# A change to a kernel

A Trainium2 kernel in Tile for eight cores. Each change is traced through the code before it is run; then its result is given, and at the end why.

## The inputs

From the reference program:

~~~python
D_MODEL = 1024
BATCH = 1
SEQ = 512
DEPTH = 2
CHUNK = 64
MEM_LEN = 256
POOL_GROUPS = 4
POOL_WINDOWS = (2, 4, 8, 16)
POOL_WIDTH = D_MODEL // 2
POOL_GC = POOL_WIDTH // POOL_GROUPS
N_HEADS = 8
HEAD_DIM = 64
ATTN_WIDTH = N_HEADS * HEAD_DIM
IDX_HEADS = 8
IDX_DIM = 64
TOPK_MAX = 256
Q_BLOCK = 128
ATTN_SCALE = HEAD_DIM ** -0.5
IDX_W_SCALE = (IDX_DIM ** -0.5) * (IDX_HEADS ** -0.5)
MEM_HEADS = 4
MEM_HEAD_DIM = 128
MEM_WIDTH = MEM_HEADS * MEM_HEAD_DIM
MEM_SCALE = MEM_HEAD_DIM ** -0.5
N_BRANCH = 3
REL_BUCKETS = 32
REL_MAX_DIST = 1024
EPS = 1e-6
NEG = -1e30
IN_SPLITS = (POOL_WIDTH, POOL_WIDTH,
             ATTN_WIDTH, ATTN_WIDTH, ATTN_WIDTH, ATTN_WIDTH,
             IDX_HEADS * IDX_DIM, IDX_DIM, IDX_HEADS,
             MEM_WIDTH, MEM_WIDTH,
             N_BRANCH * D_MODEL)
IN_COLS = sum(IN_SPLITS)
kernel_name = "hybrid_pool_dsa_mem_gated_trunk"
_drawn_inputs = setup_float32
def setup_float32(seed: int = 0) -> dict:
    key = jax.random.key(0)
    ks = jax.random.split(key, 14)
    f32 = jnp.float32
    nrm = lambda k, shape, scale: jax.random.normal(k, shape, f32) * scale
    return {
        "x": nrm(ks[0], (BATCH, SEQ, D_MODEL), 1.0),
        "mem": nrm(ks[1], (BATCH, MEM_LEN, D_MODEL), 1.0),
        "norm_g": 1.0 + nrm(ks[2], (DEPTH, D_MODEL), 0.02),
        "w_in": nrm(ks[3], (DEPTH, D_MODEL, IN_COLS), D_MODEL ** -0.5),
        "pool_w": nrm(ks[4], (DEPTH, POOL_GROUPS, POOL_GC, POOL_GC), POOL_GC ** -0.5),
        "pool_scale": 1.0 + nrm(ks[5], (DEPTH, POOL_WIDTH), 0.02),
        "mem_norm_g": 1.0 + nrm(ks[6], (DEPTH, D_MODEL), 0.02),
        "w_mem_kv": nrm(ks[7], (DEPTH, D_MODEL, 2 * MEM_WIDTH), D_MODEL ** -0.5),
        "w_branch": nrm(ks[8], (DEPTH, N_BRANCH, POOL_WIDTH, D_MODEL), POOL_WIDTH ** -0.5),
        "w_out": nrm(ks[9], (DEPTH, D_MODEL, D_MODEL), D_MODEL ** -0.5),
        "rel_bias": nrm(ks[10], (REL_BUCKETS, N_HEADS), 0.5),
        "final_g": 1.0 + nrm(ks[11], (D_MODEL,), 0.02),
    }
def setup_float32(seed=0):
    import zlib
    import numpy as np
    out = dict(_drawn_inputs(seed))
    spreads = {}
    factors = {'norm_g': 3.569, 'pool_scale': 6.372, 'mem_norm_g': 8.0, 'final_g': 2.829}
    for name, (base, spread) in spreads.items():
        noise = np.random.default_rng([zlib.crc32(name.encode()), seed]).standard_normal(out[name].shape)
        drawn = base * np.exp(spread * noise) if base else spread * noise
        out[name] = __import__('jax').numpy.asarray(drawn.astype(out[name].dtype))
    for name, factor in factors.items():
        out[name] = (out[name] * factor).astype(out[name].dtype)
    return out
def setup_inputs():
    return {k: jnp.asarray(v).astype(jnp.bfloat16) for k, v in setup_float32(0).items()}
~~~

## The kernel

This version passes the check below. Parts that the changes do not touch are left out, as marked.

~~~python
import math
from contextlib import ExitStack
import ml_dtypes
import numpy as np
import concourse.bass as bass
from concourse import mybir
AF = mybir.ActivationFunctionType
ALU = mybir.AluOpType
AX = mybir.AxisListType
BF = mybir.dt.bfloat16
FH = mybir.dt.float16
F32 = mybir.dt.float32
# ... lines 13 to 15 left out
EPS = 1e-6
# ... lines 17 to 20 left out
def input_shard_spec():
    return {
        "x": (None, ALL, None),
        "pool_w": (None, PAIR, None, None),
        "pool_scale": (None, PAIR),
# ... lines 26 to 35 left out
def _constants():
# ... lines 37 to 40 left out
    adm_row = np.zeros((8, 512), np.float32)
    bands = np.zeros((8, 128, 3, 64), np.float32)
    for c in range(8):
        b = _rel_bucket(u - 63 - 64 * c)
        onehot[c, b, u] = 1.0
        key = np.arange(512)
        adm_row[c] = np.where(key < 64 * (c + 1), 0.0, NEG)
        adm_idx[c] = np.where(key < 64 * (c + 1), -key * 1e-30, NEG).reshape(2, 256)
        w, half = WINDOWS[c // 2], c % 2
        cols = np.concatenate([half * 32 + np.arange(32), 64 + half * 32 + np.arange(32)])
        src = np.arange(128)[:, None]
        dst = cols[None, :]
        inside = (src <= dst) & (src > dst - w)
        eye = (src == dst).astype(np.float32)
        bands[c, :, 0] = inside / np.minimum(dst + 1, w) - eye
        bands[c, :, 1] = inside / w - eye
        bands[c, :, 2] = ((src - 128) > dst - w) / w
    i128 = np.eye(128, dtype=np.float32)
    i64 = np.eye(64, dtype=np.float32)
    rev = np.kron(np.eye(2), i64[::-1]).astype(np.float32)
    dup = np.zeros((128, 2, 128), np.float32)
    dup[:64, 0, :64] = dup[:64, 0, 64:] = i64
    dup[64:, 1, :64] = dup[64:, 1, 64:] = i64
    i2 = np.concatenate([i64, i64], 0)
    cbf = np.concatenate([i128, rev, dup.reshape(128, 256)], 1).astype(bf)
    cfh = np.concatenate([i128, i2], 1).astype(np.float16)
    return (
        onehot.astype(bf),
        adm_idx,
        adm_row.astype(bf),
        bands.astype(np.float16),
        cbf,
        cfh,
        dup.reshape(128, 256),
    )
def kernel(tc, ins, outs):
    nc = tc.nc
    pe, dve, act, pool, sp = nc.tensor, nc.vector, nc.scalar, nc.gpsimd, nc.sync
    x, mem, w_in = ins["x"], ins["mem"], ins["w_in"]
    out = outs[0]
    onehot_c, admidx_c, admrow_c, bands_c, cbf_c, cfh_c, dup32_c = [nc.inline_tensor(a, n) for a, n in zip(
# ... lines 82 to 87 stand in the diff
        wk = es.enter_context(tc.sbuf_pool(name="wk", bufs=1))
        tm = es.enter_context(tc.sbuf_pool(name="tm", bufs=2))
        pl = es.enter_context(tc.psum_pool(name="pl", bufs=4))
        pm = es.enter_context(tc.psum_pool(name="pm", bufs=4))
        def mm_ps(shape, dt=F32):
            return pm.tile(shape, dt, name="mm", tag="mm")
        pid = sp.partition_id()
        pair = pid // 2
        half_a = act.partition_id() % 2
        half_p = pool.partition_id() % 2
        L2 = range(2)
        ik_all = [cst.tile([128, 8, 64], FH, name=f"ik_all{l}") for l in L2]
        h_all = [cst.tile([128, 8, 8, 64], FH, name=f"h_all{l}") for l in L2]
        kv_all = [cst.tile([128, 8, 2, 256], FH, name=f"kv_all{l}") for l in L2]
        qz_all = [cst.tile([128, 8, 2, 32], FH, name=f"qz_all{l}") for l in L2]
        g_all = [cst.tile([128, 8, 3, 64], FH, name=f"g_all{l}") for l in L2]
        yy_all = [cst.tile([128, 8, 2, 32], FH, name=f"yy_all{l}") for l in L2]
        o_all = cst.tile([128, 8, 512], BF, name="o_all")
        shared = [t[:] for l in L2 for t in (ik_all[l], h_all[l], kv_all[l], qz_all[l], g_all[l], yy_all[l])] + [o_all[:]]
        cc = es.enter_context(tc.collective(replica_groups=GROUPS, shared_outs=shared, sems=13))
        sems = list(cc.sems)
        def send(dst, src, a2a=False, pat=None):
            s = sems.pop(0)
# ... lines 111 to 146 stand in the diff
                load_w(l, n, 128, pair * 128 + c)
        def load_tp(l):
            for n, c in (("mq", C_MQ), ("mz", C_MZ), ("pu", C_PU), ("pz", C_PZ)):
                load_w(l, n, 128, pair * 128 + c)
            load_w(l, "g", 384, pid * 384 + C_G)
# ... lines 152 to 225 stand in the diff
        pool.memset(qbd[:], 0.0)
        bias = cst.tile([128, 4, 512], BF, name="bias")
        def setup_bias():
            tps = mm_ps([8, 512])
# ... lines 230 to 235 stand in the diff
            sp.dma_start(out=tscr[:, :], in_=tsb[:])
            for t in range(4):
                braw = wk.tile([128, 512], BF, name="braw")
                for h2 in range(2):
                    src = bass.AP(tscr, (2 * t + h2) * 576, [[1, 64], [1, 512]])
                    sp.dma_start(out=braw[64 * h2:64 * h2 + 64, :], in_=src)
                pool.tensor_tensor(bias[:, t, :], braw[:], admr[:], op=ALU.add)
        memT = cst.tile([128, 8, 256], FH, name="memT")
        def setup_mem():
            mrs = cst.tile([128, 2], F32, name="mrs")
            for b in range(2):
                junk = wk.tile([128, 1024], BF, name="junk", tag="tmp")
                act.activation(junk[:], mem_sb[:, b, :], AF.Square, accum_out=mrs[:, b:b + 1])
            mms = cst.tile([128, 2], F32, name="mms")
            dve.tensor_scalar(mms[:], mrs[:], 1.0 / 1024, EPS, ALU.mult, ALU.add)
            mrr = cst.tile([128, 2], F32, name="mrr")
            pool.tensor_tensor(mrr[:], mms[:], mhalf[:, 0:2], op=ALU.pow)
            dg = cst.tile([128, 2, 128], F32, name="mdg")
            memn = wk.tile([128, 2, 1024], FH, name="memn", tag="R")
            for b in range(2):
                act.activation(memn[:, b, :], mem_sb[:, b, :], AF.Copy, scale=mrr[:, b:b + 1])
            for k4 in range(4):
                ps = pm.tile([128, 2, 256], FH, name="mtp", tag="mm")
                for kk in range(2):
                    for b in range(2):
                        k = 2 * k4 + kk
                        pe.transpose(ps[:, kk, 128 * b:128 * b + 128], memn[:, b, 128 * k:128 * k + 128], ident_h)
                act.copy(memT[:, 2 * k4:2 * k4 + 2, :], ps[:])
        def mem_kv(l):
            mg = wk.tile([128, 8, 256], FH, name="memg")
            for k in range(8):
                pool.tensor_scalar(mg[:, k, :], memT[:, k, :], g32[:, 3 + l, k:k + 1], None, ALU.mult)
            w = W[l]["mkv"]
            ps = mm_ps([128, 256])
            for k in range(8):
                pe.matmul(ps[:], w[:, k, 0, :], mg[:, k, :], start=k == 0, stop=k == 7)
            mk = wk.tile([128, 256], FH, name=f"mk{l}")
            act.copy(mk[:], ps[:])
            mv = wk.tile([128, 2, 128], FH, name=f"mv{l}")
            ps = mm_ps([128, 2, 128])
            for b in range(2):
                for k in range(8):
                    pe.matmul(ps[:, b, :], mg[:, k, 128 * b:128 * b + 128], w[:, k, 1, :], start=k == 0, stop=k == 7)
            act.copy(mv[:], ps[:])
            return mk, mv
        MKV = [None, None]
        def silu2(ps, nm):
            th = tm.tile([128, 256], F32, name="th")
            act.activation(th[:], ps, AF.Tanh, scale=0.5)
            zc = tm.tile([128, 256], F32, name="zc")
            act.copy(zc[:], ps)
            pool.tensor_scalar(th[:], th[:], 1.0, 0.5, ALU.add, ALU.mult)
            r = wk.tile([128, 256], FH, name=nm)
            pool.tensor_tensor(r[:], th[:], zc[:], op=ALU.mult)
# ... lines 290 to 296 stand in the diff
                for k in range(8):
                    pe.matmul(ikp[64 * hf:64 * hf + 64, :], wi[:, k, 512:576], h[:, k, :], start=k == 0, stop=k == 7, tile_position=(0, 64 * hf))
            ik_own = wk.tile([128, 64], FH, name="ik_own")
            act.copy(ik_own[:], ikp[:])
            send(ik_all[l][:], ik_own[:], pat="R p f -> S p R f")
            send(h_all[l][:], h[:], pat="R p k f -> S p R k f")
            iqp = mm_ps([128, 4, 64])
            for t in range(4):
                for k in range(8):
                    pe.matmul(iqp[:, t, :], wi[:, k, 128 * t:128 * t + 128], h[:, k, :], start=k == 0, stop=k == 7)
            act.mul(iqbd[0:64, :, 0:64], iqp[0:64, :, :], 0.125)
            dve.tensor_scalar(iqbd[64:128, :, 64:128], iqp[64:128, :, :], 0.125, None, ALU.mult)
            iwp = mm_ps([128, 8])
            for hf in range(2):
                for k in range(8):
                    pe.matmul(iwp[64 * hf:64 * hf + 64, :], h[:, k, :], wi[:, k, 576:584], start=k == 0, stop=k == 7, tile_position=(0, 64 * hf))
            iws = tm.tile([128, 4], F32, name="iws")
            for hf in range(2):
                dve.tensor_copy(iws[64 * hf:64 * hf + 64, :], iwp[64 * hf:64 * hf + 64, hf::2])
            D = wk.tile([128, 4, 64], FH, name="D")
            dve.tensor_tensor(D[:], i2.unsqueeze(1).broadcast_to([128, 4, 64]), iws[:].unsqueeze(2).broadcast_to([128, 4, 64]), op=ALU.mult)
            R = wk.tile([128, 4, 512], FH, name="R", tag="R")
            for t in range(4):
                sp_ = pl.tile([128, 512], F32, name="lg", tag="lg")
                pe.matmul(sp_[:], iqbd[:, t, :], ik_all[l][:], start=True, stop=True)
                if t % 2 == 0:
                    act.activation(R[:, t, :], sp_[:], AF.Relu)
                else:
                    dve.tensor_scalar(R[:, t, :], sp_[:], 0.0, None, ALU.max)
            sps = mm_ps([128, 256])
            for hf in range(2):
                for t in range(4):
                    pe.matmul(sps[64 * hf:64 * hf + 64, :], D[:, t, :], R[:, t, 256 * hf:256 * hf + 256], start=t == 0, stop=t == 3, tile_position=(0, 64 * hf))
            S = wk.tile([128, 256], F32, name="S")
            dve.tensor_tensor(S[:], sps[:], am[:], op=ALU.add)
            top = wk.tile([128, 128], F32, name="top")
            cur = S
            for r in range(16):
                dve.max(top[:, 8 * r:8 * r + 8], cur[:])
                if r < 15:
# ... lines 337 to 342 stand in the diff
            ta = tm.tile([128, 128], F32, name="ta")
            act.copy(ta[:], tps[:, 0, :])
            tb = tm.tile([128, 128], F32, name="tb")
            dve.tensor_tensor(tb[:], ta[:], tps[:, 1, :], op=ALU.max)
            thr = tm.tile([128, 1], F32, name="thr")
# ... lines 348 to 475 stand in the diff
                sm = tm.tile([128, 1], F32, name="sm")
                act.activation(P[:], lg[:], AF.Exp, bias=ng[:], accum_out=sm[:])
                ri = tm.tile([128, 1], F32, name="ri")
                dve.reciprocal(ri[:], sm[:])
# ... lines 480 to 513 stand in the diff
            for k in range(4):
                pe.transpose(ps[64 * j:64 * j + 64, k, :], o[:, 4 * j + k, :], ident_h, tile_position=(0, 64 * j))
        act.copy(orow[:, 0:256], ps[:].rearrange("p k f -> p (k f)")[:, 0:256])
        dve.tensor_copy(orow[:, 256:512], ps[:].rearrange("p k f -> p (k f)")[:, 256:512])
        send(o_all[:], orow[:], pat="R p f -> S p R f")
        for r in range(8):
            for j in range(2):
                (sp if j else act).dma_start(out=out[0, 64 * r:64 * r + 64, 512 * j:512 * j + 512], in_=o_all[64 * j:64 * j + 64, r, :])
~~~

## The check

Each version is built for the chip and then run in the instruction-level simulator with its race detector on. The run must end, and the outputs must be finite and agree with the reference within bounds. A version can fail by a data race, a semaphore race, a deadlock, NaN or inf, wrong values, a read of memory that it has not written, or a refusal by the build. The simulator fills memory that was never written with NaN and refuses most reads of bytes that still belong to an earlier tile. Tile gives a tile its slot at its first write; tiles of one tag take their slots in the order in which the code first writes them, while other ready work may be reordered; a deadlock over slots is found when the kernel is built.

## Change 1, to the kernel above

~~~diff
--- before.py
+++ after.py
@@ -82,6 +82,7 @@
         _constants(), ["c_onehot", "c_admidx", "c_admrow", "c_bands", "c_bf", "c_fh", "c_dup32"])]
     tscr = nc.dram_tensor("t_scratch", [8, 576], BF)
     with ExitStack() as es:
+        es.enter_context(tc.manual_schedule(engines={mybir.EngineType.PE, mybir.EngineType.SP}))
         cst = es.enter_context(tc.sbuf_pool(name="cst", bufs=1))
         wp = es.enter_context(tc.sbuf_pool(name="wp", bufs=3))
         w1 = es.enter_context(tc.sbuf_pool(name="w1", bufs=1))
@@ -111,36 +112,46 @@
             kw = dict(rearrange=pat) if a2a else dict(repeat=pat)
             n = cc.remote_dma_broadcast_einops(dst, src, remote_sem=s, **kw)
             cc.wait_inc(s, n, acquire=[dst])
+        act.preload_act_table(AF.Exp)
         x_sb = wk.tile([64, 1024], BF, name="x_sb", tag="acc")
         sp.dma_start(out=x_sb[:], in_=x[0, :, :])
         cbf = cst.tile([128, 512], BF, name="cbf")
-        sp.dma_start(out=cbf[:], in_=cbf_c[:, :])
+        act.dma_start(out=cbf[:, 0:128], in_=cbf_c[:, 0:128])
         ident, rev = cbf[:, 0:128], cbf[:, 128:256]
-        gvec = cst.tile([128, 5, 8], BF, name="gvec")
-        for i, (t, l) in enumerate([("norm_g", 0), ("norm_g", 1), ("final_g", None), ("mem_norm_g", 0), ("mem_norm_g", 1)]):
-            src = ins[t][l, :] if l is not None else ins[t][:]
-            act.dma_start(out=gvec[:, i, :], in_=src.rearrange("(k p) -> p k", p=128))
+        grow = cst.tile([40, 128], BF, name="grow")
+        act.dma_start(out=grow[0:16, :], in_=ins["norm_g"][:, :].rearrange("l (k p) -> (l k) p", p=128))
+        act.dma_start(out=grow[16:24, :], in_=ins["final_g"][:].rearrange("(k p) -> k p", p=128))
+        act.dma_start(out=grow[24:40, :], in_=ins["mem_norm_g"][:, :].rearrange("l (k p) -> (l k) p", p=128))
+        g32 = cst.tile([128, 5, 8], F32, name="g32")
+        ones = cst.tile([128, 128], F32, name="ones")
+        dve.memset(ones[:], 1.0)
+        onec = cst.tile([128, 1], BF, name="onec")
+        dve.memset(onec[:], 1.0)
+        mhalf = cst.tile([128, 2], F32, name="mhalf")
+        dve.memset(mhalf[:], -0.5)
         cfh = cst.tile([128, 192], FH, name="cfh")
-        act.dma_start(out=cfh[:], in_=cfh_c[:, :])
         ident_h, i2 = cfh[:, 0:128], cfh[:, 128:192]
-        g32 = cst.tile([128, 5, 8], F32, name="g32")
-        dve.tensor_copy(g32[:], gvec[:])
-        ones = cst.tile([128, 128], BF, name="ones")
-        dve.memset(ones[:], 1.0)
-        mhalf = cst.tile([128, 64], F32, name="mhalf")
-        dve.memset(mhalf[:], -0.5)
+        am = cst.tile([128, 256], F32, name="am")
+        dup32 = cst.tile([128, 256], F32, name="dup32")
         W = [dict() for _ in L2]
+        sync = mybir.DependencyInfo(mybir.DependencyClass.Sync, mybir.DependencyReason.DATA)
+        loads = []
+        def ld(dst, src):
+            i = sp.dma_start(out=dst, in_=src)
+            if len(loads) >= 3:
+                tc.add_manual_dep(i.ins, loads[-3].ins.name, sync, reason="bounded queue of loads")
+            loads.append(i)
         def load_w(l, name, cols, c0):
             t = w1.tile([128, 8, cols], BF, name=f"w_{name}", tag=f"w_{name}")
             src = w_in[l, :, bass.ds(c0, cols)] if not isinstance(c0, int) else w_in[l, :, c0:c0 + cols]
-            sp.dma_start(out=t[:], in_=src.rearrange("(k p) c -> p k c", p=128))
+            ld(t[:], src.rearrange("(k p) c -> p k c", p=128))
             W[l][name] = t
         def load_idx(l):
             t = w1.tile([128, 8, 584], BF, name="w_idx", tag="w_idx")
             src = w_in[l, :, C_IQ:C_IQ + 584].rearrange("(k p) c -> p k c", p=128)
-            sp.dma_start(out=t[:, :, 512:584], in_=src[:, :, 512:584])
-            sp.dma_start(out=t[:, 0:4, 0:512], in_=src[:, 0:4, 0:512])
-            sp.dma_start(out=t[:, 4:8, 0:512], in_=src[:, 4:8, 0:512])
+            ld(t[:, :, 512:584], src[:, :, 512:584])
+            ld(t[:, 0:4, 0:512], src[:, 0:4, 0:512])
+            ld(t[:, 4:8, 0:512], src[:, 4:8, 0:512])
             W[l]["idx"] = t
         def load_attn(l):
             for n, c in (("k", C_AK), ("v", C_AV), ("q", C_AQ), ("z", C_AZ)):
@@ -152,74 +163,84 @@
         def load_mkv(l):
             t = w1.tile([128, 8, 2, 128], BF, name="w_mkv", tag="w_mkv")
             for i in range(2):
-                sp.dma_start(out=t[:, :, i, :], in_=ins["w_mem_kv"][l, :, bass.ds(pair * 128 + 512 * i, 128)].rearrange("(k p) c -> p k c", p=128))
+                ld(t[:, :, i, :], ins["w_mem_kv"][l, :, bass.ds(pair * 128 + 512 * i, 128)].rearrange("(k p) c -> p k c", p=128))
             W[l]["mkv"] = t
         def load_br(l):
             for b in (0, 2, 1):
                 t = wp.tile([128, 4, 1024], BF, name=f"w_br{b}", tag="w_br")
                 src = ins["w_branch"][l, b, :, :].rearrange("(k p) c -> p k c", p=128)
                 for i in range(2):
-                    sp.dma_start(out=t[:, 2 * i:2 * i + 2, :], in_=src[:, 2 * i:2 * i + 2, :])
+                    ld(t[:, 2 * i:2 * i + 2, :], src[:, 2 * i:2 * i + 2, :])
                 W[l][f"br{b}"] = t
         def load_out(l):
             t = w1.tile([128, 8, 1024], BF, name="w_out", tag="w_out")
             src = ins["w_out"][l, :, :].rearrange("(k p) c -> p k c", p=128)
             for i in range(4):
-                sp.dma_start(out=t[:, 2 * i:2 * i + 2, :], in_=src[:, 2 * i:2 * i + 2, :])
+                ld(t[:, 2 * i:2 * i + 2, :], src[:, 2 * i:2 * i + 2, :])
             W[l]["out"] = t
         load_idx(0)
-        am = cst.tile([128, 256], F32, name="am")
+        ld(cfh[:], cfh_c[:, :])
         for hf in range(2):
-            act.dma_start(out=am[64 * hf:64 * hf + 64, :], in_=admidx_c[bass.ds(act.partition_id(), 1), hf, :].broadcast_to([64, 256]))
-        dup32 = cst.tile([128, 256], F32, name="dup32")
-        act.dma_start(out=dup32[:], in_=dup32_c[:, :])
+            ld(am[64 * hf:64 * hf + 64, :], admidx_c[bass.ds(pid, 1), hf, :].broadcast_to([64, 256]))
         load_attn(0)
+        ld(dup32[:], dup32_c[:, :])
         mem_sb = wk.tile([128, 2, 1024], BF, name="mem_sb", tag="hh")
-        sp.dma_start(out=mem_sb[:], in_=mem[0, :, :].rearrange("(b p) c -> p b c", p=128))
+        ld(mem_sb[:], mem[0, :, :].rearrange("(b p) c -> p b c", p=128))
         load_mkv(0)
         relb = cst.tile([32, 8], BF, name="relb")
-        sp.dma_start(out=relb[:], in_=ins["rel_bias"][:, :])
+        ld(relb[:], ins["rel_bias"][:, :])
         oh = cst.tile([32, 576], BF, name="oh")
-        sp.dma_start(out=oh[:], in_=onehot_c[bass.ds(pid, 1), :, :].rearrange("a p c -> (a p) c"))
+        ld(oh[:], onehot_c[bass.ds(pid, 1), :, :].rearrange("a p c -> (a p) c"))
         admr = cst.tile([128, 512], BF, name="admr")
-        sp.dma_start(out=admr[:], in_=admrow_c[bass.ds(pid, 1), :].broadcast_to([128, 512]))
+        ld(admr[:], admrow_c[bass.ds(pid, 1), :].broadcast_to([128, 512]))
+        ld(cbf[:, 128:512], cbf_c[:, 128:512])
         band = cst.tile([128, 3, 64], FH, name="band")
-        sp.dma_start(out=band[:], in_=bands_c[bass.ds(pid, 1), :, :, :].rearrange("a p b c -> (a p) b c"))
+        ld(band[:], bands_c[bass.ds(pid, 1), :, :, :].rearrange("a p b c -> (a p) b c"))
         pw = cst.tile([128, 2, 128], BF, name="pw")
         psc16 = cst.tile([128, 2], BF, name="psc16")
         psc = cst.tile([128, 2], F32, name="psc")
-        sp.dma_start(out=pw[:], in_=ins["pool_w"][:, 0, :, :].rearrange("l p c -> p l c"))
-        sp.dma_start(out=psc16[:], in_=ins["pool_scale"][:, :].rearrange("l p -> p l"))
-        dve.tensor_copy(psc[:], psc16[:])
+        ld(pw[:], ins["pool_w"][:, 0, :, :].rearrange("l p c -> p l c"))
+        ld(psc16[:], ins["pool_scale"][:, :].rearrange("l p -> p l"))
         load_tp(0)
-        load_br(0)
-        load_out(0)
-        load_mkv(1)
-        load_idx(1)
-        load_attn(1)
-        load_tp(1)
-        load_br(1)
-        load_out(1)
         xT = cst.tile([128, 8, 64], F32, name="xT")
+        ssq = cst.tile([64, 2], F32, name="ssq")
+        j0 = wk.tile([64, 512], BF, name="j0")
+        act.activation(j0[:], x_sb[:, 0:512], AF.Square, accum_out=ssq[:, 0:1])
+        j1 = wk.tile([64, 512], BF, name="j1")
+        dve.tensor_tensor_reduce(j1[:], x_sb[:, 512:1024], x_sb[:, 512:1024], 1.0, 0.0, ALU.mult, ALU.add, ssq[:, 1:2])
+        gps = pm.tile([128, 40], BF, name="gps", tag="mm")
+        pe.transpose(gps[:], grow[:], ident[0:40, 0:40])
+        act.copy(g32[:], gps[:].rearrange("p (a k) -> p a k", a=5))
         xps = pm.tile([128, 8, 64], BF, name="xps", tag="mm")
         for k in range(8):
             pe.transpose(xps[:, k, :], x_sb[:, 128 * k:128 * k + 128], ident[0:64, 0:64])
-        dve.tensor_copy(xT[:], xps[:])
-        def norm(gi, dt, nm):
-            sq = wk.tile([128, 8, 64], BF, name="sq")
-            act.activation(sq[:], xT[:], AF.Square)
+        act.copy(xT[:], xps[:])
+        i64f = cst.tile([64, 64], F32, name="i64f")
+        pool.tensor_copy(i64f[:], ident[0:64, 0:64])
+        def norm(gi, nm, ss):
             xg = wk.tile([128, 8, 64], F32, name="xg")
             pool.tensor_tensor(xg[:], xT[:], g32[:, gi, :].unsqueeze(2).broadcast_to([128, 8, 64]), op=ALU.mult)
-            ss = mm_ps([128, 64])
-            for k in range(8):
-                pe.matmul(ss[:], ones[:], sq[:, k, :], start=k == 0, stop=k == 7)
-            ms = tm.tile([128, 64], F32, name="ms")
-            dve.tensor_scalar(ms[:], ss[:], 1.0 / 1024, EPS, ALU.mult, ALU.add)
-            rs = tm.tile([128, 64], F32, name="rs")
-            pool.tensor_tensor(rs[:], ms[:], mhalf[:], op=ALU.pow)
-            h = wk.tile([128, 8, 64], dt, name=nm, tag="h_own")
-            dve.tensor_tensor(h[:], xg[:], rs[:].unsqueeze(1).broadcast_to([128, 8, 64]), op=ALU.mult)
+            ms = tm.tile([64, 1], F32, name="ms")
+            if ss is None:
+                ss = mm_ps([64, 1])
+                for k in range(8):
+                    pe.matmul(ss[:], sq[:, k, :], onec[:], start=k == 0, stop=k == 7)
+                dve.tensor_scalar(ms[:], ss[:], 1.0 / 1024, EPS, ALU.mult, ALU.add)
+            else:
+                dve.tensor_tensor(ms[:], ss[:, 0:1], ss[:, 1:2], op=ALU.add)
+                dve.tensor_scalar(ms[:], ms[:], 1.0 / 1024, EPS, ALU.mult, ALU.add)
+            rs = tm.tile([64, 1], F32, name="rs")
+            pool.tensor_tensor(rs[:], ms[:], mhalf[0:64, 0:1], op=ALU.pow)
+            dgr = tm.tile([64, 64], F32, name="dgr")
+            dve.tensor_scalar(dgr[:], i64f[:], rs[:], None, ALU.mult)
+            bc = mm_ps([128, 64])
+            pe.matmul(bc[:], ones[0:64, :], dgr[:], start=True, stop=True)
+            h = wk.tile([128, 8, 64], FH, name=nm, tag="h_own")
+            for j in range(2):
+                r = slice(4 * j, 4 * j + 4)
+                dve.tensor_tensor(h[:, r], xg[:, r], bc[:].unsqueeze(1).broadcast_to([128, 4, 64]), op=ALU.mult)
             return h
+        sq = wk.tile([128, 8, 64], BF, name="sq")
         iqbd = cst.tile([128, 4, 128], FH, name="iqbd")
         qbd = cst.tile([128, 4, 128], FH, name="qbd")
         pool.memset(iqbd[:], 0.0)
@@ -230,6 +251,7 @@
             tps2 = mm_ps([8, 64])
             pe.matmul(tps[:], relb[:], oh[:, 0:512], start=True, stop=True)
             pe.matmul(tps2[:], relb[:], oh[:, 512:576], start=True, stop=True)
+            dve.tensor_copy(psc[:], psc16[:])
             tsb = cst.tile([8, 576], BF, name="tsb")
             act.copy(tsb[:, 0:512], tps[:])
             act.copy(tsb[:, 512:576], tps2[:])
@@ -290,7 +312,7 @@
             return r
         for l in L2:
             w = W[l]
-            h = norm(l, FH, "h_own")
+            h = norm(l, "h_own", ssq if l == 0 else None)
             wi = w["idx"]
             ikp = mm_ps([128, 64])
             for hf in range(2):
@@ -337,6 +359,132 @@
                     nxt = wk.tile([128, 256], F32, name=f"cur{r % 2}")
                     dve.match_replace(nxt[:], top[:, 8 * r:8 * r + 8], cur[:], -3e38)
                     cur = nxt
+            if l == 0:
+                setup_mem()
+                MKV[0] = mem_kv(0)
+                setup_bias()
+                load_br(0)
+                load_out(0)
+                load_idx(1)
+                load_mkv(1)
+                load_attn(1)
+                load_tp(1)
+                load_br(1)
+                load_out(1)
+            else:
+                MKV[1] = mem_kv(1)
+            hh = wk.tile([128, 8, 8, 32], FH, name="hh", tag="hh")
+            hv = h_all[l][:].rearrange("p s k f -> p k s f")
+            act.copy(hh[:, 0:4], hv[:, 0:4, :, bass.ds(half_a * 32, 32)])
+            pool.tensor_copy(hh[:, 4:8], hv[:, 4:8, :, bass.ds(half_p * 32, 32)])
+            def proj(name):
+                ps = mm_ps([128, 256])
+                for k in range(8):
+                    pe.matmul(ps[:], w[name][:, k, :], hh[:, k, :, :], start=k == 0, stop=k == 7)
+                return ps
+            s8 = lambda ap: ap.rearrange("p (s f) -> p s f", s=8)
+            kv = wk.tile([128, 2, 256], FH, name="kv")
+            act.copy(kv[:, 0, :], proj("k")[:])
+            ps = mm_ps([128, 2, 128])
+            for b in range(2):
+                for k in range(8):
+                    pe.matmul(ps[:, b, :], hh[:, k, 4 * b:4 * b + 4, :], w["v"][:, k, :], start=k == 0, stop=k == 7)
+            act.copy(kv[:, 1, :], ps[:])
+            send(kv_all[l][:], kv[:], pat="R p a f -> S p R a f")
+            qz = wk.tile([128, 8, 2, 32], FH, name="qz")
+            act.mul(qz[:, :, 0, :], s8(proj("q")[:]), 0.125)
+            zs = silu2(proj("z")[:], "zs")
+            pool.tensor_copy(qz[:, :, 1, :], s8(zs[:]))
+            send(qz_all[l][:], qz[:], a2a=True, pat="R p S a f -> S p R a f")
+            mk, mv = MKV[l]
+            mq = wk.tile([128, 256], FH, name="mq")
+            act.copy(mq[:], proj("mq")[:])
+            yy = wk.tile([128, 8, 2, 32], FH, name="yy")
+            u = wk.tile([128, 4, 128], FH, name="u")
+            ups = mm_ps([128, 512])
+            for k in range(8):
+                pe.matmul(ups[:], w["pu"][:, k, :], h_all[l][:, :, k, :], start=k == 0, stop=k == 7)
+            uT = wk.tile([128, 512], FH, name="uT", tag="uT")
+            act.copy(uT[:], ups[:])
+            mlg = mm_ps([128, 2, 256])
+            for b in range(2):
+                pe.matmul(mlg[:, b, :], mq[:, 128 * b:128 * b + 128], mk[:], start=True, stop=True)
+            nmx = tm.tile([128, 2], F32, name="nmx")
+            dve.tensor_reduce(nmx[:], mlg[:], axis=AX.X, op=ALU.max, negate=True)
+            nms = tm.tile([128, 2], F32, name="nms")
+            pool.tensor_scalar(nms[:], nmx[:], 128 ** -0.5, None, ALU.mult)
+            mP = wk.tile([128, 2, 256], FH, name="mP")
+            msum = tm.tile([128, 2], F32, name="msum")
+            for b in range(2):
+                act.activation(mP[:, b, :], mlg[:, b, :], AF.Exp, bias=nms[:, b:b + 1], scale=128 ** -0.5, accum_out=msum[:, b:b + 1])
+            mri = tm.tile([128, 2], F32, name="mri")
+            dve.reciprocal(mri[:], msum[:])
+            mdiag = wk.tile([128, 2, 128], FH, name="mdiag")
+            for b in range(2):
+                pool.tensor_scalar(mdiag[:, b, :], ident_h, mri[:, b:b + 1], None, ALU.mult)
+            utp = pm.tile([128, 4, 128], FH, name="utp", tag="mm")
+            for j in range(4):
+                pe.transpose(utp[:, j, :], uT[:, 128 * j:128 * j + 128], ident_h)
+            act.copy(u[:], utp[:])
+            mzs = silu2(proj("mz")[:], "mzs")
+            mpt = mm_ps([128, 2, 256])
+            for kb in range(2):
+                for b in range(2):
+                    pe.matmul(mpt[:, kb, 128 * b:128 * b + 128], mP[:, b, 128 * kb:128 * kb + 128], mdiag[:, b, :], start=True, stop=True)
+            mPT = wk.tile([128, 2, 256], FH, name="mPT")
+            act.copy(mPT[:], mpt[:])
+            pps = mm_ps([128, 256])
+            for j in range(4):
+                pe.matmul(pps[:, 64 * j:64 * j + 64], u[:, j, :], band[:, 0 if j == 0 else 1, :], start=True, stop=j == 0)
+                if j:
+                    pe.matmul(pps[:, 64 * j:64 * j + 64], u[:, j - 1, :], band[:, 2, :], start=False, stop=True)
+            pld = wk.tile([128, 256], FH, name="pld")
+            act.copy(pld[:], pps[:])
+            pzs = silu2(proj("pz")[:], "pzs")
+            myp = mm_ps([128, 256])
+            for kb in range(2):
+                pe.matmul(myp[:], mv[:, kb, :], mPT[:, kb, :], start=kb == 0, stop=kb == 1)
+            mys = tm.tile([128, 256], F32, name="mys", tag="mxs")
+            act.copy(mys[:], myp[:])
+            pool.tensor_tensor(yy[:, :, 1, :], s8(mys[:]), s8(mzs[:]), op=ALU.mult)
+            mxp = mm_ps([128, 256])
+            pe.matmul(mxp[:], pw[:, l, :], pld[:], start=True, stop=True)
+            mxs = tm.tile([128, 256], F32, name="mxs", tag="mxs")
+            act.activation(mxs[:], mxp[:], AF.Copy, scale=psc[:, l:l + 1])
+            pool.tensor_tensor(yy[:, :, 0, :], s8(mxs[:]), s8(pzs[:]), op=ALU.mult)
+            send(yy_all[l][:], yy[:], a2a=True, pat="R p S a f -> S p R a f")
+            gt = wk.tile([128, 8, 3, 64], FH, name="gt")
+            for i in range(3):
+                ps = mm_ps([128, 512])
+                for k in range(8):
+                    pe.matmul(ps[:], w["g"][:, k, 128 * i:128 * i + 128], h_all[l][:, :, k, :], start=k == 0, stop=k == 7)
+                act.activation(gt[:, :, i, :], s8(ps[:]), AF.Tanh, scale=0.5)
+            send(g_all[l][:], gt[:], a2a=True, pat="R p S a f -> S p R a f")
+            gall = g_all[l][:].rearrange("p r i f -> p (r i) f")
+            a2 = lambda ap: ap.rearrange("p t (a f) -> p t a f", a=2)
+            for hf in range(2):
+                q = slice(64 * hf, 64 * hf + 64)
+                dve.tensor_copy(a2(qbd[q, :, 64 * hf:64 * hf + 64]), qz_all[l][q, :, 0, :].rearrange("p (t a) f -> p t a f", a=2))
+            lgs = []
+            for t in range(4):
+                lg = pl.tile([128, 512], F32, name="lg", tag="lg")
+                pe.matmul(lg[:], qbd[:, t, :], kv_all[l][:, 2 * t:2 * t + 2, 0, :], start=True, stop=False)
+                pe.matmul(lg[:], rev, bias[:, t, :].rearrange("p (s a f) -> p a s f", s=8, a=2), start=False, stop=False)
+                lgs.append(lg)
+            acc = wk.tile([128, 512], F32, name="acc", tag="acc")
+            acc8 = acc[:].rearrange("p (r f) -> p r f", r=8)
+            def branch(b, rhs):
+                ps = mm_ps([128, 8, 64])
+                for oc in range(8):
+                    for k in range(4):
+                        pe.matmul(ps[:, oc, :], w[f"br{b}"][:, k, 128 * oc:128 * oc + 128], rhs(k), start=k == 0, stop=k == 3)
+                return ps
+            ps = branch(0, lambda k: yy_all[l][:, 2 * k:2 * k + 2, 0, :])
+            dve.scalar_tensor_tensor(acc8, gall[:, 0:8, :], 1.0, ps[:], ALU.add, ALU.mult)
+            ps = branch(2, lambda k: yy_all[l][:, 2 * k:2 * k + 2, 1, :])
+            tmp = wk.tile([128, 512], F32, name="tmp", tag="tmp")
+            dve.scalar_tensor_tensor(tmp[:].rearrange("p (r f) -> p r f", r=8), gall[:, 16:24, :], 1.0, ps[:], ALU.add, ALU.mult)
+            pool.tensor_tensor(acc[:], acc[:], tmp[:], op=ALU.add)
             tps = mm_ps([128, 2, 128])
             pe.matmul(tps[:, 0, :], dup32[:, 0:128], top[:], start=True, stop=True)
             pe.matmul(tps[:, 1, :], dup32[:, 128:256], top[:, ::-1], start=True, stop=True)
@@ -348,128 +496,17 @@
             dve.tensor_reduce(thr[:], tb[:], axis=AX.X, op=ALU.min)
             M = wk.tile([128, 256], BF, name="M")
             dve.tensor_scalar(M[:], S[:], thr[:], NEG, ALU.is_lt, ALU.mult)
-            hh = wk.tile([128, 8, 8, 32], FH, name="hh", tag="hh")
-            hv = h_all[l][:].rearrange("p s k f -> p k s f")
-            act.copy(hh[:, 0:4], hv[:, 0:4, :, bass.ds(half_a * 32, 32)])
-            pool.tensor_copy(hh[:, 4:8], hv[:, 4:8, :, bass.ds(half_p * 32, 32)])
-            def proj(name):
-                ps = mm_ps([128, 256])
-                for k in range(8):
-                    pe.matmul(ps[:], w[name][:, k, :], hh[:, k, :, :], start=k == 0, stop=k == 7)
-                return ps
-            kv = wk.tile([128, 2, 256], FH, name="kv")
-            act.copy(kv[:, 0, :], proj("k")[:])
-            ps = mm_ps([128, 2, 128])
-            for b in range(2):
-                for k in range(8):
-                    pe.matmul(ps[:, b, :], hh[:, k, 4 * b:4 * b + 4, :], w["v"][:, k, :], start=k == 0, stop=k == 7)
-            act.copy(kv[:, 1, :], ps[:])
-            send(kv_all[l][:], kv[:], pat="R p a f -> S p R a f")
-            qz = wk.tile([128, 8, 2, 32], FH, name="qz")
-            act.mul(qz[:, :, 0, :], proj("q")[:].rearrange("p (s f) -> p s f", s=8), 0.125)
-            zs = silu2(proj("z")[:], "zs")
-            pool.tensor_copy(qz[:, :, 1, :], zs[:].rearrange("p (s f) -> p s f", s=8))
-            send(qz_all[l][:], qz[:], a2a=True, pat="R p S a f -> S p R a f")
-            if l == 0:
-                setup_mem()
-            mk, mv = mem_kv(l)
-            mq = wk.tile([128, 256], FH, name="mq")
-            act.copy(mq[:], proj("mq")[:])
-            yy = wk.tile([128, 8, 2, 32], FH, name="yy")
-            mlg = mm_ps([128, 2, 256])
-            for b in range(2):
-                pe.matmul(mlg[:, b, :], mq[:, 128 * b:128 * b + 128], mk[:], start=True, stop=True)
-            nmx = tm.tile([128, 2], F32, name="nmx")
-            dve.tensor_reduce(nmx[:], mlg[:], axis=AX.X, op=ALU.max, negate=True)
-            nms = tm.tile([128, 2], F32, name="nms")
-            pool.tensor_scalar(nms[:], nmx[:], 128 ** -0.5, None, ALU.mult)
-            mP = wk.tile([128, 2, 256], FH, name="mP")
-            msum = tm.tile([128, 2], F32, name="msum")
-            for b in range(2):
-                act.activation(mP[:, b, :], mlg[:, b, :], AF.Exp, bias=nms[:, b:b + 1], scale=128 ** -0.5, accum_out=msum[:, b:b + 1])
-            mri = tm.tile([128, 2], F32, name="mri")
-            dve.reciprocal(mri[:], msum[:])
-            mdiag = wk.tile([128, 2, 128], FH, name="mdiag")
-            for b in range(2):
-                pool.tensor_scalar(mdiag[:, b, :], ident_h, mri[:, b:b + 1], None, ALU.mult)
-            mpt = mm_ps([128, 2, 256])
-            for kb in range(2):
-                for b in range(2):
-                    pe.matmul(mpt[:, kb, 128 * b:128 * b + 128], mP[:, b, 128 * kb:128 * kb + 128], mdiag[:, b, :], start=True, stop=True)
-            mPT = wk.tile([128, 2, 256], FH, name="mPT")
-            act.copy(mPT[:], mpt[:])
-            myp = mm_ps([128, 256])
-            for kb in range(2):
-                pe.matmul(myp[:], mv[:, kb, :], mPT[:, kb, :], start=kb == 0, stop=kb == 1)
-            mys = tm.tile([128, 256], F32, name="mys", tag="mxs")
-            act.copy(mys[:], myp[:])
-            mzs = silu2(proj("mz")[:], "mzs")
-            pool.tensor_tensor(yy[:, :, 1, :], mys[:].rearrange("p (s f) -> p s f", s=8), mzs[:].rearrange("p (s f) -> p s f", s=8), op=ALU.mult)
-            u = wk.tile([128, 4, 128], FH, name="u")
-            ups = mm_ps([128, 512])
-            for k in range(8):
-                pe.matmul(ups[:], w["pu"][:, k, :], h_all[l][:, :, k, :], start=k == 0, stop=k == 7)
-            uT = wk.tile([128, 512], FH, name="uT", tag="uT")
-            act.copy(uT[:], ups[:])
-            utp = pm.tile([128, 4, 128], FH, name="utp", tag="mm")
-            for j in range(4):
-                pe.transpose(utp[:, j, :], uT[:, 128 * j:128 * j + 128], ident_h)
-            act.copy(u[:], utp[:])
-            pps = mm_ps([128, 256])
-            for j in range(4):
-                pe.matmul(pps[:, 64 * j:64 * j + 64], u[:, j, :], band[:, 0 if j == 0 else 1, :], start=True, stop=j == 0)
-                if j:
-                    pe.matmul(pps[:, 64 * j:64 * j + 64], u[:, j - 1, :], band[:, 2, :], start=False, stop=True)
-            pld = wk.tile([128, 256], FH, name="pld")
-            act.copy(pld[:], pps[:])
-            mxp = mm_ps([128, 256])
-            pe.matmul(mxp[:], pw[:, l, :], pld[:], start=True, stop=True)
-            mxs = tm.tile([128, 256], F32, name="mxs", tag="mxs")
-            act.activation(mxs[:], mxp[:], AF.Copy, scale=psc[:, l:l + 1])
-            pzs = silu2(proj("pz")[:], "pzs")
-            pool.tensor_tensor(yy[:, :, 0, :], mxs[:].rearrange("p (s f) -> p s f", s=8), pzs[:].rearrange("p (s f) -> p s f", s=8), op=ALU.mult)
-            send(yy_all[l][:], yy[:], a2a=True, pat="R p S a f -> S p R a f")
-            gt = wk.tile([128, 8, 3, 64], FH, name="gt")
-            for i in range(3):
-                ps = mm_ps([128, 512])
-                for k in range(8):
-                    pe.matmul(ps[:], w["g"][:, k, 128 * i:128 * i + 128], h_all[l][:, :, k, :], start=k == 0, stop=k == 7)
-                act.activation(gt[:, :, i, :], ps[:].rearrange("p (s f) -> p s f", s=8), AF.Tanh, scale=0.5)
-            send(g_all[l][:], gt[:], a2a=True, pat="R p S a f -> S p R a f")
-            gall = g_all[l][:].rearrange("p r i f -> p (r i) f")
-            if l == 0:
-                setup_bias()
-            dve.tensor_copy(qbd[0:64, :, 0:64].rearrange("p t (a f) -> p t a f", a=2), qz_all[l][0:64, :, 0, :].rearrange("p (t a) f -> p t a f", a=2))
-            dve.tensor_copy(qbd[64:128, :, 64:128].rearrange("p t (a f) -> p t a f", a=2), qz_all[l][64:128, :, 0, :].rearrange("p (t a) f -> p t a f", a=2))
-            lgs = []
+            dupm = cbf[:, 256:512]
+            yT = wk.tile([128, 4, 64], FH, name="yT")
+            zv = qz_all[l][:, :, 1, :].rearrange("p (t a) f -> p t a f", a=2)
+            Mv = M[:].rearrange("p (s a f) -> p a s f", s=4, a=2)
             for t in range(4):
-                lg = pl.tile([128, 512], F32, name="lg", tag="lg")
-                pe.matmul(lg[:], qbd[:, t, :], kv_all[l][:, 2 * t:2 * t + 2, 0, :], start=True, stop=False)
-                pe.matmul(lg[:], rev, bias[:, t, :].rearrange("p (s a f) -> p a s f", s=8, a=2), start=False, stop=False)
-                lgs.append(lg)
-            acc = wk.tile([128, 512], F32, name="acc", tag="acc")
-            def branch(b, rhs):
-                ps = mm_ps([128, 8, 64])
-                for oc in range(8):
-                    for k in range(4):
-                        pe.matmul(ps[:, oc, :], w[f"br{b}"][:, k, 128 * oc:128 * oc + 128], rhs(k), start=k == 0, stop=k == 3)
-                return ps
-            for i, (b, s) in enumerate(((0, 0), (2, 1))):
-                ps = branch(b, lambda k: yy_all[l][:, 2 * k:2 * k + 2, s, :])
-                if i == 0:
-                    dve.scalar_tensor_tensor(acc[:].rearrange("p (r f) -> p r f", r=8), gall[:, 8 * b:8 * b + 8, :], 1.0, ps[:], ALU.add, ALU.mult)
-                else:
-                    tmp = wk.tile([128, 512], F32, name="tmp", tag="tmp")
-                    dve.scalar_tensor_tensor(tmp[:].rearrange("p (r f) -> p r f", r=8), gall[:, 8 * b:8 * b + 8, :], 1.0, ps[:], ALU.add, ALU.mult)
-                    pool.tensor_tensor(acc[:], acc[:], tmp[:], op=ALU.add)
-            dupm = cbf[:, 256:512]
-            yps = mm_ps([128, 4, 128])
-            yT = wk.tile([128, 4, 64], FH, name="yT")
-            for t in range(4):
+                lgv = lgs[t][:].rearrange("p (a s f) -> p a s f", a=2, s=8)
+                for hf in range(2):
+                    pe.matmul(lgv[:, :, 4 * hf:4 * hf + 4, :], dupm[:, 128 * hf:128 * hf + 128], Mv, start=False, stop=hf == 1)
+            PTs = [None] * 4
+            def weights_t(t):
                 lg = lgs[t]
-                for hf in range(2):
-                    lgv = lg[:].rearrange("p (a s f) -> p a s f", a=2, s=8)
-                    pe.matmul(lgv[:, :, 4 * hf:4 * hf + 4, :], dupm[:, 128 * hf:128 * hf + 128], M[:].rearrange("p (s a f) -> p a s f", s=4, a=2), start=False, stop=hf == 1)
                 ng = tm.tile([128, 1], F32, name="ng")
                 dve.tensor_reduce(ng[:], lg[:], axis=AX.X, op=ALU.max, negate=True)
                 P = tm.tile([128, 512], FH, name="P")
@@ -480,34 +517,42 @@
                 dg = tm.tile([128, 128], FH, name="dg")
                 dve.tensor_scalar(dg[:], ident_h, ri[:], None, ALU.mult)
                 ptp = mm_ps([128, 4, 128])
+                for i in range(4):
+                    pe.matmul(ptp[:, i, :], P[:, 128 * i:128 * i + 128], dg[:], start=True, stop=True)
+                PT = tm.tile([128, 4, 128], FH, name="PT")
+                act.copy(PT[:, 0:2], ptp[:, 0:2])
+                dve.tensor_copy(PT[:, 2:4], ptp[:, 2:4])
+                PTs[t] = PT
+            def values_t(t):
+                yps = mm_ps([128, 128])
                 for a in range(2):
                     for b in range(2):
-                        pe.matmul(ptp[:, 2 * a + b, :], P[:, 256 * a + 128 * b:256 * a + 128 * b + 128], dg[:], start=True, stop=True)
-                PT = tm.tile([128, 4, 128], FH, name="PT")
-                if t % 2:
-                    act.copy(PT[:], ptp[:])
-                else:
-                    dve.tensor_copy(PT[:], ptp[:])
-                for a in range(2):
-                    for b in range(2):
-                        pe.matmul(yps[:, t, :], kv_all[l][:, 2 * t + a, 1, 128 * b:128 * b + 128], PT[:, 2 * a + b, :], start=a + b == 0, stop=a + b == 2)
-            zv = qz_all[l][:, :, 1, :].rearrange("p (t a) f -> p t a f", a=2)
-            for hf in range(2):
-                q = slice(64 * hf, 64 * hf + 64)
-                dve.tensor_tensor(yT[q].rearrange("p t (a f) -> p t a f", a=2), yps[q, :, 64 * hf:64 * hf + 64].rearrange("p t (a f) -> p t a f", a=2), zv[q], op=ALU.mult)
+                        pe.matmul(yps[:], kv_all[l][:, 2 * t + a, 1, 128 * b:128 * b + 128], PTs[t][:, 2 * a + b, :], start=a + b == 0, stop=a + b == 2)
+                for hf in range(2):
+                    q = slice(64 * hf, 64 * hf + 64)
+                    dve.tensor_tensor(yT[q, t, :].rearrange("p (a f) -> p a f", a=2), yps[q, 64 * hf:64 * hf + 64].rearrange("p (a f) -> p a f", a=2), zv[q, t], op=ALU.mult)
+            weights_t(0)
+            for t in range(1, 4):
+                weights_t(t)
+                values_t(t - 1)
+            values_t(3)
             ps = branch(1, lambda k: yT[:, k, :])
             mg = wk.tile([128, 8, 64], FH, name="mg")
             for j in range(2):
                 r = slice(4 * j, 4 * j + 4)
                 t1 = tm.tile([128, 4, 64], F32, name="mgt")
                 dve.scalar_tensor_tensor(t1[:], gall[:, 8 + 4 * j:12 + 4 * j, :], 1.0, ps[:, r, :], ALU.add, ALU.mult)
-                dve.tensor_tensor(mg[:, r, :], t1[:], acc[:].rearrange("p (r f) -> p r f", r=8)[:, r, :], op=ALU.add)
-            ops = mm_ps([128, 8, 64])
-            for oc in range(8):
-                for k in range(8):
-                    pe.matmul(ops[:, oc, :], w["out"][:, k, 128 * oc:128 * oc + 128], mg[:, k, :], start=k == 0, stop=k == 7)
-            dve.scalar_tensor_tensor(xT[:], ops[:], 0.5, xT[:], ALU.mult, ALU.add)
-        o = norm(2, FH, "o_own")
+                dve.tensor_tensor(mg[:, r, :], t1[:], acc8[:, r, :], op=ALU.add)
+            for j in range(2):
+                r = slice(4 * j, 4 * j + 4)
+                ops = mm_ps([128, 4, 64])
+                for oc in range(4):
+                    for k in range(8):
+                        c = 128 * (4 * j + oc)
+                        pe.matmul(ops[:, oc, :], w["out"][:, k, c:c + 128], mg[:, k, :], start=k == 0, stop=k == 7)
+                dve.scalar_tensor_tensor(xT[:, r], ops[:], 0.5, xT[:, r], ALU.mult, ALU.add)
+                act.activation(sq[:, r], xT[:, r], AF.Square)
+        o = norm(2, "o_own", None)
         orow = wk.tile([128, 512], BF, name="orow", tag="uT")
         ps = pm.tile([128, 4, 128], FH, name="otp", tag="mm")
         for j in range(2):
~~~

### Trace

1. Hunks in order.
- `manual_schedule` puts PE and SP in written order.
- Constants: `cbf` is loaded in two parts; `grow` [40,128] replaces `gvec`; `ones` becomes F32; `onec`, `ssq`, `i64f`, `j0`, `j1` are new; `mhalf` shrinks.
- `ld` chains each load to the third before it, and all weight loads use it.
- Layer-1 loads move into the `l == 0` block.
- `norm` is rebuilt over a [64,1] sum, a diagonal `dgr` and a broadcast matmul `bc`; `sq` becomes one shared tile.
- `setup_mem`, `mem_kv`, `setup_bias` move ahead of `hh`; the `tps` mask block moves after the branches.
- The pool branch interleaves with the memory branch; attention splits into `weights_t`/`values_t`; `ops` splits into two `mm` tiles.

2. Gains layout. `grow` rows 0-15 are norm_g (l,k), 16-23 final_g, 24-39 mem_norm_g: 40 rows, all written. `pe.transpose(gps[:], grow[:], ident[0:40, 0:40])` gives [128,40], viewed as a=5, k=8. So a=0,1 are norm_g, 2 final, 3,4 memory, matching `g32[:, 3 + l, ...]` and `norm(2, ...)`. The BF transpose output has an even, contiguous run, which is the form the Trainium skill's PSUM page says lands at its own addresses. Closed.

3. Norm arithmetic. Layer 0: `ssq[:, 0:1]` gets the squares of columns 0-511 on ACT, `ssq[:, 1:2]` those of 512-1023 on DVE; their sum times 1/1024 plus EPS is raised to -0.5. Later norms: `sq[:, k, :]` [128,64] against `onec` [128,1] gives [64,1] over eight k. `dgr` is diag(rs), and `ones[0:64, :]` transposed times `dgr` gives bc[p,n] = rs[n]. Both operands are F32. The multiply into `h` takes one PSUM input, `bc`. `sq` is unwritten at `norm(0)`, but that call takes the `else` arm; both halves are written by `act.activation(sq[:, r], ...)` at layer 0's end before `norm(1)`. Closed.

4. Split constants. `ident` is columns 0-127, written by the ACT DMA. `rev` and `dupm` are columns 128-511, written by `ld(cbf[:, 128:512], ...)` before the first bias matmul in code. `cfh`, `am`, `dup32` each have an `ld` ahead of their readers. `psc` is now cast inside `setup_bias`, before `mxs` reads it. No byte is read unwritten.

5. Can written SP order deadlock? After `setup_bias` SP issues br(0), out(0), then idx(1), mkv(1), attn(1), tp(1), br(1), out(1). The four `tscr`/`braw` rounds sit before these, so bias does not queue behind them. w_idx's layer-0 readers precede `top`; w_mkv's are in `mem_kv(0)`, already written. k, v, q, z, mq, mz, pu, pz, g are read by layer-0 matmuls that need only loaded weights and `h_all`. The three w_br slots hold br0, br2, br1; layer 1's br0 waits for layer 0's `branch(0)`, which needs `yy_all`. No printed SP instruction of layer 0 follows `load_out(1)`. The engine that issues `cc.remote_dma_broadcast_einops` is not printed, so an SP trigger there cannot be shown. The chain `loads[-3]` always points backwards: fourth to first, last to third-last. No printed cycle.

6. Can written PE order deadlock over four `mm` slots? A stall needs a consumer that depends on later PE work. `tps`, `tps2` end in ACT copies; `ups` ends in `uT`; `mlg` in `nmx` and the two Exp; `mpt`, `pps`, `myp`, `mxp` in copies. `lgs` holds four `lg` slots past the mask matmuls, whose source `M` needs `tps`, an `mm` tile, the ACT copy `ta`, and DVE work on `S` and `top`. The layer-1 `sp_` tiles wait for the layer-0 Exp reads. For attention: weights 0, weights 1, values 0, weights 2, values 1, weights 3, values 2, values 3. `PT` has two slots; PT2 needs PT0 free, and values 0 comes before weights 2 on PE. Closed.

7. Shared slots in `wk`. `mem_sb` then `hh`: `setup_mem` now precedes `hh`. R(0), `memn`, R(1) follow the reading order. `junk` then `tmp`; `x_sb` then `acc`: earlier readers all precede. `mk0`, `mv0` and `mk1`, `mv1` are separate names.

8. PSUM sharing. ACT reads `ptp[:, 0:2]` while DVE reads `ptp[:, 2:4]` of one bank, which collides if simultaneous by the skill's PSUM page. Tile orders two engines on one bank within a tensor. `lg` is opened with `start=True` and stays open; the matmuls between go to other tiles, thus other banks, so nothing clears its bits.

9. Values. `zv[q, t]` is [64,2,32], as are the `yT` and `yps` views. `a2` fills the same diagonal blocks of `qbd`; off-diagonal zeros remain. gall slices 0:8, 16:24, 8:16 match branches 0, 2, 1. `ops` half j uses c = 128·(4j+oc), from 0 to 896, and writes `xT[:, r]`. The sends keep the order ik, h, kv, qz, yy, g twice, then o: 13.

10. Space per partition, padded to 32 bytes. Weights: 9344 + 16384 + 6144 + 4096 + 16384 + 24576 = 76928. Shared buffers: 53248. Other `cst`: 21440, plus 1024 for `mdg`. `tm`: 8032 × 2 = 16064. `wk`: 45184, including 2048 for `j0` and `j1`. Total 212864 without `mdg`, 213888 with it. The skill's SBUF page gives about 208 KiB usable, 212992 bytes. `mdg` is never written in the printed code, and a slot is given at first write, so it claims none. The total fits by 128 bytes. The margin is thin and the limit approximate; the sum alone does not show a refusal.

11. Forecast. No order, value or unwritten read fails in the printed lines. The riskiest new access is layer 1's br0 load under written SP order; it closes because every layer-0 SP transfer printed comes before it. What remains is the narrow space margin, a possible refusal, and the unprinted issuer of the sends, a possible hang. The expected result is a pass.

Verdict before the run: it passes the check (chance of passing: 69 in 100).

### Result

The version was refused by the build.

~~~text
ValueError: Not enough space for pool "tm" with 15.6875 kb per partition, max_allocated=0 in MemoryType.SB. There was 14.65625 kb per partition left
Pool allocated at kernel.py:103
~~~

## Trying a fix

The build asks 15.6875 KiB per partition for pool `tm`, or 16064 bytes, the 8032 × 2 of step 10. Only 14.65625 KiB, or 15008 bytes, remain, so 1056 bytes are missing. `tm` is merely the pool that no longer fits. Step 10 let `mdg` claim nothing and put the limit at 212992. Its total with `mdg`, less the shortfall, is 212832, so likely that unwritten tile is counted too. The change added `j0` and `j1` to `wk`, each 512 BF elements, 1024 bytes, under tags of their own. Neither is read: only `ssq` is wanted from them. Those two lines set the refusal off. A repair must free 1056 bytes. Lodging both in the existing `uT` and `tmp` slots frees 2048 and keeps the new norm whole.

~~~diff
--- before.py
+++ after.py
@@ -205,7 +205,7 @@
         xT = cst.tile([128, 8, 64], F32, name="xT")
         ssq = cst.tile([64, 2], F32, name="ssq")
-        j0 = wk.tile([64, 512], BF, name="j0")
+        j0 = wk.tile([64, 512], BF, name="j0", tag="uT")
         act.activation(j0[:], x_sb[:, 0:512], AF.Square, accum_out=ssq[:, 0:1])
-        j1 = wk.tile([64, 512], BF, name="j1")
+        j1 = wk.tile([64, 512], BF, name="j1", tag="tmp")
         dve.tensor_tensor_reduce(j1[:], x_sb[:, 512:1024], x_sb[:, 512:1024], 1.0, 0.0, ALU.mult, ALU.add, ssq[:, 1:2])
         gps = pm.tile([128, 40], BF, name="gps", tag="mm")
~~~

The `uT` slot already has 1024 bytes and the `tmp` slot 2048, so neither grows; `wk` falls by 2048 and 992 bytes are left over. `j0` precedes layer 0's `uT`, and `j1` precedes `junk`. Each is held only by its own write, which needs `x_sb` alone, so no slot cycle arises. The remaining risk is what the refusal hid: a deadlock under written PE and SP order, the unprinted issuer of the sends, or a race. Chance of passing: 80 in 100.

The patched version passed the check.

The run confirms that the two tags free enough room and that no second fault was hidden behind the refusal; it was a simulator run, not one on a chip. It does not settle whether `mdg` is counted, since the patch frees more than the shortfall with or without it. The patch cures the fault and keeps the new norm. It gives up only private slots: `uT` now follows `j0`, and `junk` follows `j1`. Dropping the unused `mdg` request, untested here, would free at most 1024 bytes, 32 fewer than the 1056 missing, so it would not cure the refusal alone.

## Why change 1 failed

A pool has to fit in what the earlier pools leave; the refusal itself states that rule. The change added 2176 bytes net: 2048 in `wk`, 512 in `cst` (`grow`, `onec`, `ssq`, `i64f` and the wider `ones`, less `gvec` and the smaller `mhalf`), less 384 in `tm`. By subtraction the passing kernel had 1120 bytes spare, which protected the same `tm` pool there.

On a chip. The build refuses this version, so no program exists and nothing reaches a chip.

The trace in hindsight. Step 10 went wrong. Its `tm` figure matches the message exactly, but it then dropped 1024 bytes: "`mdg` is never written in the printed code, and a slot is given at first write, so it claims none". When a slot is handed out does not say how much room a pool reserves. `dg = cst.tile([128, 2, 128], F32, name="mdg")` is a printed request, and with it the trace's own total, 213888, exceeds 212992 by 896.

The message likely counts `mdg`: with it the implied limit lies 160 bytes below 208 KiB, without it 1184 below. The printed lines do not explain the 160 bytes, and the run does not decide between the two readings.

Even on its own reading, step 10 treated 128 bytes under an approximate limit as a fit, and step 11 forecast a pass. With `mdg` counted, the passing kernel sums to 211712 bytes, below 212992, and the changed one to 213888, above it, which pointed to a refusal. The hang that step 11 kept open did not show: the patched version passed.

Step 5 has a slip without effect. `loads[-3]` is read before the append, so the last load is chained to the fourth-last, not to the third-last; the chain still points backwards.

To carry over. When a change adds or enlarges tiles in a nearly full SBUF, add up the largest padded tile of each tag times that tag's `bufs`. Work the total out with and without any tile that is requested but never written. If the total reaches an approximate limit, or misses it by only a few bytes, do not count it as a fit.
